# A change to a kernel

A Trainium2 kernel in Tile. Each change is traced through the code before it is run; then its result is given, and at the end why.

## The inputs

From the reference program:

~~~python
D_MODEL = 1024
BATCH = 1
SEQ = 1024
DEPTH = 2
GRID_W = 64
CTX_LEN = 256
N_MIXERS = 2
EPS = 1e-6
CHUNK = 128
A_WIDTH = 2 * D_MODEL
A_GROUPS = 8
A_GROUP_DIM = A_WIDTH // A_GROUPS
HEAD_DIM = 64
N_HEADS = D_MODEL // HEAD_DIM
N_KV_HEADS = 4
Q_PER_KV = N_HEADS // N_KV_HEADS
WINDOW = 128
BLOCK = 128
ROPE_THETA = 10000.0
N_FREQ = HEAD_DIM // 4
QKV_DIM = (N_HEADS + 2 * N_KV_HEADS) * HEAD_DIM
FFN_DIM = 2816
CONV_W = 3
N_LAYERS_A = (DEPTH + 1) // 2
N_LAYERS_B = DEPTH // 2
kernel_name = "hybrid_gmlp_swa_convglu_dit"
_drawn_inputs = setup_inputs
def setup_inputs(seed: int = 0) -> dict:
    key = jax.random.key(seed)
    ks = jax.random.split(key, 24)
    n = lambda k, shape: jax.random.normal(k, shape, jnp.float32)
    D, E, F = D_MODEL, A_WIDTH, FFN_DIM
    return {
        "x": n(ks[0], (BATCH, SEQ, D)),
        "c": n(ks[1], (BATCH, D)),
        "ctx": n(ks[2], (BATCH, CTX_LEN, D)),
        "c_ctx": n(ks[3], (D,)),
        "ada_w": n(ks[4], (DEPTH, D, 6 * D)) * (0.5 * D ** -0.5),
        "ada_b": n(ks[5], (DEPTH, 6 * D)) * 0.01,
        "norm_g": 1.0 + 0.05 * n(ks[6], (DEPTH, 4, D)),
        "a_w_in": n(ks[7], (N_LAYERS_A, D, 2 * E)) * D ** -0.5,
        "a_ln_g": 1.0 + 0.05 * n(ks[8], (N_LAYERS_A, E)),
        "a_ln_b": 0.02 * n(ks[9], (N_LAYERS_A, E)),
        "a_w_s": n(ks[10], (N_LAYERS_A, A_GROUPS, CHUNK, CHUNK)) * CHUNK ** -0.5,
        "a_b_s": 1.0 + 0.05 * n(ks[11], (N_LAYERS_A, A_GROUPS, CHUNK)),
        "a_w_out": n(ks[12], (N_LAYERS_A, E, D)) * E ** -0.5,
        "b_w_qkv": n(ks[13], (N_LAYERS_B, D, QKV_DIM)) * D ** -0.5,
        "b_b_qkv": 0.02 * n(ks[14], (N_LAYERS_B, QKV_DIM)),
        "b_sink": n(ks[15], (N_LAYERS_B, N_HEADS)),
        "b_w_o": n(ks[16], (N_LAYERS_B, N_HEADS * HEAD_DIM, D)) * (N_HEADS * HEAD_DIM) ** -0.5,
        "f_w_up": n(ks[17], (DEPTH, D, 2 * F)) * D ** -0.5,
        "f_conv_w": n(ks[18], (DEPTH, CONV_W, F)) * CONV_W ** -0.5,
        "f_conv_b": 0.02 * n(ks[19], (DEPTH, F)),
        "f_w_down": n(ks[20], (DEPTH, F, D)) * F ** -0.5,
    }
def setup_inputs(seed=0):
    import zlib
    import numpy as np
    out = dict(_drawn_inputs(seed))
    spreads = {}
    factors = {'a_ln_g': 5.141, 'a_ln_b': 8.0, 'a_b_s': 5.321, 'b_sink': 8.0, 'f_conv_b': 7.998}
    for name, (base, spread) in spreads.items():
        noise = np.random.default_rng([zlib.crc32(name.encode()), seed]).standard_normal(out[name].shape)
        drawn = base * np.exp(spread * noise) if base else spread * noise
        out[name] = __import__('jax').numpy.asarray(drawn.astype(out[name].dtype))
    for name, factor in factors.items():
        out[name] = (out[name] * factor).astype(out[name].dtype)
    return out
~~~

## The kernel

This version passes the check below. Parts that the changes do not touch are left out, as marked.

~~~python
from contextlib import ExitStack
import numpy as np
import concourse.bass as bass
import concourse.tile as tile
from concourse import mybir
from concourse.masks import make_identity
from concourse._compat import with_exitstack
F32 = mybir.dt.float32
F32R = mybir.dt.float32r
AF = mybir.ActivationFunctionType
ALU = mybir.AluOpType
P = 128
D = 1024
KD = D // P
SEQ = 1024
CTX = 256
E = 2048
FFN = 2816
NF = FFN // P
EPS = 1e-6
# ... lines 21 to 31 left out
):
# ... lines 33 to 45 left out
    V, S, G, T = Engine(nc.vector, "V"), Engine(nc.scalar, "S"), Engine(nc.gpsimd, "G"), Engine(nc.tensor, "T")
    Q = Engine(nc.sync, "Q")
    const = ctx.enter_context(tc.tile_pool(name="const", bufs=1))
    sb = ctx.enter_context(tc.tile_pool(name="sb", bufs=1))
    stage_pool = {}
    def open_pool(name):
        if stage_pool:
            stage_pool.pop("guard").__exit__(None, None, None)
        stage_pool["guard"] = tc.tile_pool(name=name, bufs=1, reuse_waits="tile")
# ... lines 55 to 57 left out
    dr = ctx.enter_context(tc.tile_pool(name="dr", bufs=1, space=bass.MemoryType.DRAM))
    uid = [0]
    def nm(s):
        uid[0] += 1
        return f"{s}_{uid[0]}"
    def t_raw():
        return sb.tile([P, 1024], F32, name=nm("raw"), tag="raw", bufs=3)
    def t_row(dt=F32, shape=(P, 1024)):
        return sb.tile(list(shape), dt, name=nm("row"), tag="row", bufs=10)
    def t_tmp(shape=(P, 648), dt=F32):
        return stage_pool["pool"].tile(list(shape), dt, name=nm("tmp"), tag="tmp", bufs=8)
    def t_big(shape, dt=F32R):
        return stage_pool["pool"].tile(list(shape), dt, name=nm("big"), tag="big", bufs=8)
    def t_act(shape=(P, 2, 644), dt=F32R):
        return stage_pool["pool"].tile(list(shape), dt, name=nm("act"), tag="act", bufs=6)
    def t_y(shape=(P, 5, 1024), dt=F32):
        return stage_pool["pool"].tile(list(shape), dt, name=nm("y"), tag="y", bufs=1)
    def t_acc():
        return stage_pool["pool"].tile([P, 1024], F32, name=nm("acc"), tag="acc", bufs=2)
    def t_gate():
        return sb.tile([P, 1024], F32, name=nm("gate"), tag="gate", bufs=2)
    def t_sm(w=2):
        return sb.tile([P, w], F32, name=nm("sm"), tag="sm", bufs=24)
    def t_w(tag, dt=F32R, shape=(P, 1024)):
        return sb.tile(list(shape), dt, name=nm(tag), tag=tag, bufs=4)
    def psA(shape=(P, 2, 512)):
        return ps.tile(list(shape), F32, name=nm("psA"), tag="psA", bufs=2)
    def psB(shape=(P, 512)):
        return ps.tile(list(shape), F32, name=nm("psB"), tag="psB", bufs=4)
    def wsplit(dview, a):
        raw = t_raw()
        Q.dma_start(raw.rearrange("p (a b) -> p a b", a=a), dview)
        hi, lo = t_w("wh"), t_w("wl")
# ... lines 91 to 98 left out
        T.matmul(p, wh, xh, start=first, stop=False)
        T.matmul(p, wh, xl, start=False, stop=False)
        T.matmul(p, wl, xh, start=False, stop=last)
    vec = lambda v: v.rearrange("(k p) -> k p", p=P)
    def load_rows(dviews):
        R = sum(v.shape[0] for v in dviews)
        rows = t_tmp((P, P))
# ... lines 106 to 110 left out
    def cols_of(rows, R, name, wide=False):
        p = psA((P, P)) if wide else psB((P, P))
        T.transpose(out=p[:, :R], in_=rows[:R, :], identity=ident[:R, :R])
# ... lines 114 to 119 left out
    ones_f = t_tmp((P, P))
    G.memset(ones_f, 1.0)
    S.copy(ones_r, ones_f)
    ones = ones_r.bitcast(F32)
    mhalf = const.tile([P, 1], F32, name="mhalf")
    G.memset(mhalf, -0.5)
    mone = const.tile([P, 2], F32, name="mone")
    G.memset(mone, -1.0)
# ... lines 128 to 132 left out
    slots = {}
    def mod_cols(l, m, s):
        if (l, m) not in slots:
            slots[(l, m)] = len(slots)
        return modc[:, slots[(l, m)], s, :]
    def finish_cols(l, m, s, p, ks):
        dst = mod_cols(l, m, s)[:, ks]
        V.tensor_tensor(out=dst, in0=p, in1=abcols[:, 48 * l + 8 * m:48 * l + 8 * m + 8][:, ks], op=ALU.add)
        if m in (1, 4):
# ... lines 142 to 149 stand in the diff
            for s, acc in zip(streams, accs):
                cc = ccols[:, 8 * s + k:8 * s + k + 1]
                if k == 0:
                    V.tensor_scalar(out=acc, in0=raw, scalar1=cc, scalar2=None, op0=ALU.mult)
                else:
                    V.scalar_tensor_tensor(out=acc, in0=raw, scalar=cc, in1=acc, op0=ALU.mult, op1=ALU.add)
            yield
        if m in (2, 5):
            bb, ng = t_row(), t_row()
            Q.dma_start(bb, ada_b[l, m * D:(m + 1) * D].partition_broadcast(P))
# ... lines 160 to 166 stand in the diff
                    hs = slice(h * 512, (h + 1) * 512)
                    p = psB()
                    T.matmul(p, ones_r, hi[:, hs], start=True, stop=False)
                    T.matmul(p, ones_r, lo[:, hs], start=False, stop=True)
                    V.tensor_tensor(out=g[:, hs], in0=p, in1=bb[:, hs], op=ALU.add)
                V.tensor_tensor(out=g, in0=g, in1=ng, op=ALU.mult)
                gates[(l, m, s)] = g
        else:
            for s, acc in zip(streams, accs):
                if (l, m) == (0, 0):
                    p = psB()
                    for k in range(KD):
                        T.matmul(p[:, k:k + 1], acc[:, k * P:(k + 1) * P], ones[:, 0:1], start=True, stop=True)
                    finish_cols(l, m, s, p[:, 0:KD], slice(0, KD))
                    continue
                tot = t_sm(KD)
                for q in range(2):
                    p = psB((P, 4, P))
                    for k in range(4):
                        kk = 4 * q + k
                        T.transpose(out=p[:, k, :], in_=acc[:, kk * P:(kk + 1) * P], identity=ident)
                    V.tensor_reduce(out=tot[:, 4 * q:4 * q + 4], in_=p, op=ALU.add, axis=mybir.AxisListType.X)
                finish_cols(l, m, s, tot, slice(0, KD))
        yield
    gates = {}
    def chain(*gens):
        for g in gens:
            yield from g
    def step(gen, n=1):
        for _ in range(n):
            next(gen, None)
    xs = [None] + [dr.tile([10 * P, D], F32, name=f"xs{i}") for i in range(1, 4)]
    xT = [dr.tile([P, KD, 10 * P], F32, name=f"xT{i}") for i in range(4)]
    vscr = [dr.tile([5 * P, E], F32, name=f"vscr{i}") for i in range(2)]
    qscr = dr.tile([SEQ, 2 * D], F32, name="qscr")
    qraw = dr.tile([3, P, 512], F32, name="qraw")
    oscr = dr.tile([P, KD, 2, SEQ], F32, name="oscr")
    actd = dr.tile([NF, P, SEQ], F32, name="actd")
    woscr = dr.tile([2, KD, P, 2, 512], F32, name="woscr")
    def src_row(stage, t):
        if stage == 0:
            return x_in[0, t * P:(t + 1) * P, :] if t < 8 else ctx_in[0, (t - 8) * P:(t - 7) * P, :]
# ... lines 209 to 215 stand in the diff
        S.activation(junk, src, AF.Square, accum_out=ss)
        G.tensor_scalar(out=ss, in0=ss, scalar1=1.0 / D, scalar2=EPS, op0=ALU.mult, op1=ALU.add)
        G.tensor_tensor(out=r, in0=ss, in1=mhalf, op=ALU.pow)
        return r
# ... lines 220 to 232 stand in the diff
    def hk(hb, z, k):
        if (z, k // 2) not in hb:
            hb[z, k // 2] = t_big((P, 2, 648))
        return hb[z, k // 2][:, k % 2, :]
    def build(hb, stage, l, mi, segs, zeros, W):
        tms = {}
        def load(k):
            tms[k] = t_tmp()
            for a, b in zeros:
                G.memset(tms[k][:, a:b], 0.0)
            for col, tok, n in segs:
                Q.dma_start(tms[k][:, col:col + n], xT[stage][:, k, tok:tok + n])
        load(0)
        load(1)
        yield
        for k in range(KD):
            if k + 2 < KD:
                load(k + 2)
            tm = tms.pop(k)
            for col, tok, n in segs:
                s = 0 if tok < SEQ else 1
                V.tensor_scalar(out=tm[:, col:col + n], in0=tm[:, col:col + n],
                                scalar1=mod_cols(l, mi + 1, s)[:, k:k + 1], scalar2=mod_cols(l, mi, s)[:, k:k + 1],
                                op0=ALU.mult, op1=ALU.add)
# ... lines 257 to 259 left out
    def halo(hb, xt, l, mi, c, col):
        tm = t_sm(KD)
        V.tensor_tensor(out=tm, in0=xt[:, :, c], in1=mod_cols(l, mi + 1, 0), op=ALU.mult)
        V.tensor_tensor(out=tm, in0=tm, in1=mod_cols(l, mi, 0), op=ALU.add)
# ... lines 264 to 266 left out
    def up_cols(p, w, hb, c0, hw, halves=(0, 1)):
        wh, wl = w
        for k in range(KD):
            for i, (a, z) in enumerate(((wh, 0), (wh, 1), (wl, 0))):
                b = hk(hb, z, k)
                for h in halves:
                    T.matmul(p[:, h, :hw], a[:, k, :], b[:, c0 + h * hw:c0 + (h + 1) * hw],
                             start=(k == 0 and i == 0), stop=(k == KD - 1 and i == 2))
    def wo_steps():
        for k in range(KD):
            raw = t_raw()
            Q.dma_start(raw, w_o[0, k * P:(k + 1) * P, :])
            hi, lo = t_w("wh"), t_w("wl")
            S.copy(hi, raw)
            V.tensor_sub(lo, raw, hi)
            for z, (w, eng) in enumerate(((hi, S), (lo, G))):
                eng.dma_start(woscr[:, k, :, z, :].rearrange("h p n -> p h n"),
                              w.bitcast(F32).rearrange("p (h n) -> p h n", h=2))
            yield
    active, mode = [], {"wide": False}
    def tick():
        for gen in list(active):
            if next(gen, 1):
                active.remove(gen)
    def flushes(wide=False):
        while active:
            mode["wide"] = wide
# ... lines 294 to 314 stand in the diff
        box = []
        def y():
            if not box:
                box.append(t_y())
            return box[0]
        return y
    def down_group(w, f0, nf, acts, joff, y, first, order, last=None, build=iter(()), mids=()):
        units = {}
        def get(h, u):
# ... lines 324 to 327 left out
        part = {}
        def mms(h, i, fs):
            if (h, i) not in part:
                part[(h, i)] = psB()
            j = joff[i]
            for f in fs:
                wh, wl = get(h, f // 2)
                ah, al = acts[f // 2]
                mm3(part[(h, i)], ah[:, f % 2, j:j + P], al[:, f % 2, j:j + P], wh[:, f % 2, :], wl[:, f % 2, :],
# ... lines 337 to 345 left out
        lead = {i: nf - 2 for i in order[:3]} if last is not None else {}
# ... lines 347 to 363 left out
    def finisher(stage, tiles, y, gate, order, on_flip=None):
# ... lines 365 to 421 left out
        hi, lo = t_w("wh"), t_w("wl")
# ... lines 423 to 426 left out
        raw, hi, lo = raws.pop((nb, u))
# ... lines 428 to 434 left out
        pt, tm = pts[k], t_tmp()
        gg, sh = mod_cols(0, 1, 0)[:, k:k + 1], mod_cols(0, 0, 0)[:, k:k + 1]
# ... lines 437 to 443 left out
        wh, wl = w0[0, k // 2]
# ... lines 445 to 450 left out
        T.transpose(out=p, in_=rows[:R, :], identity=ident[:R, :R])
# ... lines 452 to 460 left out
    b1 = AdaBlock(1, 1)
# ... lines 462 to 466 left out
        V.tensor_scalar(out=xn0[:, i, :], in0=xn0[:, i, :], scalar1=r, scalar2=None, op0=ALU.mult)
# ... lines 468 to 476 left out
    b2 = AdaBlock(2, 2)
# ... lines 478 to 596 left out
    def gmlp(si, hb, tiles, gate, extra, between, pre_last, on_flip=None, head=None):
        order = list(range(5))
        st = const.tile([P, 5, 24], F32, name=nm("st"))
# ... lines 600 to 632 left out
        G.tensor_scalar(out=rs, in0=mv[:, :, 1], scalar1=EPS, scalar2=None, op0=ALU.add)
        G.tensor_tensor(out=rs, in0=rs, in1=mhalf.to_broadcast([P, 5]), op=ALU.pow)
        V.scalar_tensor_tensor(out=nmr, in0=mv[:, :, 0], scalar=-1.0, in1=rs, op0=ALU.mult, op1=ALU.mult)
# ... lines 636 to 657 left out
        def s_part(f, wide=False):
# ... lines 659 to 662 left out
            if wide:
                pw = psA((P, 2, 2, 2 * P))
                pq = [pw[:, 0], pw[:, 1], psB((P, 2, 2 * P))]
            else:
                pq = [psB((P, 2, 2 * P)) for _ in range(3)]
# ... lines 668 to 688 left out
        groups = [(0, 2), (2, 4), (6, 4), (10, 6)]
# ... lines 690 to 711 left out
    def ffn(l, stage, hb, W, nb, tiles, joff, gate, extra, pre_last, n_extra=1):
        hw, nbh = W // 2, 1 if nb <= 512 else 2
        bw = nb // nbh
        halves = tuple(range(nbh))
        order = list(range(len(tiles)))
        y = lazy_y()
        groups = [4, 4, 4, 4, 6]
# ... lines 719 to 721 left out
        def ab(f, fi, acts):
            wa = w_cols(w_up[l], f * P)
            pa = psA()
            up_cols(pa, wa, hb, 0, hw)
            wb = w_cols(w_up[l], FFN + f * P)
# ... lines 727 to 730 left out
            cv = t_tmp()
            c = cv[:, 0:nb]
            G.tensor_scalar(out=c, in0=a[:, 2:2 + nb], scalar1=cw[:, NF + f:NF + f + 1],
                            scalar2=cols["cb", l][:, f:f + 1], op0=ALU.mult, op1=ALU.add)
            V.scalar_tensor_tensor(out=c, in0=a[:, 1:1 + nb], scalar=cw[:, f:f + 1], in1=c,
                                   op0=ALU.mult, op1=ALU.add)
            V.scalar_tensor_tensor(out=c, in0=a[:, 3:3 + nb], scalar=cw[:, 2 * NF + f:2 * NF + f + 1], in1=c,
                                   op0=ALU.mult, op1=ALU.add)
            S.activation(c, c, AF.Gelu_apprx_tanh)
            c2 = c.rearrange("p (a b) -> p a b", a=nbh)
            V.tensor_tensor(out=c2, in0=pb[:, 0:nbh, 0:bw], in1=c2, op=ALU.mult)
            if fi % 2 == 0:
                acts.append((t_act(), t_act()))
            ah, al = acts[-1]
            S.copy(ah[:, fi % 2, 0:nb], c)
            V.tensor_sub(al[:, fi % 2, 0:nb], c, ah[:, fi % 2, 0:nb])
        for gi, gn in enumerate(groups):
            acts, f0 = [], f
            for fi in range(gn):
                ab(f, fi, acts)
                f += 1
                step(extra, n_extra)
                if fi == 0 and pend:
                    pend.pop()()
            if gi < len(groups) - 1:
                pend.append(lambda f0=f0, gn=gn, acts=acts, gi=gi:
                            down_group(w_down[l], f0, gn, acts, joff, y, gi == 0, order))
# ... lines 758 to 764 stand in the diff
        pool = stage_pool["pool"]
        off = {n: 2 if n in ("a11", "a12") else 0 for n in COMBOS}
        HL = {}
        for n in COMBOS:
            for c in range(2):
# ... lines 770 to 827 stand in the diff
                            w_up[l][:, col:col + P].rearrange("(k p) n -> p k n", p=P))
            def pair(src, names):
                n = src.shape[-1]
                hi, lo = t_w("wh"), t_w("wl")
# ... lines 832 to 844 stand in the diff
            pair(t13[:, 0:1024], ("t1", "t3"))
            yield
# ... lines 847 to 924 stand in the diff
            V.scalar_tensor_tensor(out=c, in0=a[:, 0:N], scalar=cw[:, f:f + 1], in1=c, op0=ALU.mult, op1=ALU.add)
# ... lines 926 to 943 stand in the diff
        ks = list(range(n0, NF)) + list(range(n0))
        NL = 6
        def act_hl(k):
            raw = t_raw()
            Q.dma_start(raw, actd[k])
            hl = [pool.tile([P, 1024], F32R, name=nm("a" + z), tag="a" + z, bufs=8) for z in "hl"]
            split_into(hl, raw)
            return hl
# ... lines 952 to 962 stand in the diff
            banks = [pair[i // 2][:, i % 2, :] for i in range(4)] + [psB() for _ in range(4)]
            ws, hls = {}, {}
            def step_(n, i):
                (ah, al), (wh, wl) = hls[n], ws[n]
                tk = slice(i * P, (i + 1) * P)
                mm3(banks[i], ah[:, tk], al[:, tk], wh, wl, n == 0, n == NF - 1)
            def fetch(n):
                hls[n] = act_hl(ks[n])
                if n % 2 == 0:
                    raw = t_raw()
                    for j in range(2):
                        Q.dma_start(raw[:, j * 512:(j + 1) * 512],
                                    w_down[l][ks[n + j] * P:(ks[n + j] + 1) * P, h * 512:(h + 1) * 512])
                    hi, lo = t_w("wh"), t_w("wl")
                    split_into((hi, lo), raw)
                    for j in range(2):
                        ws[n + j] = hi[:, j * 512:(j + 1) * 512], lo[:, j * 512:(j + 1) * 512]
            nk = NF - NL if h == 1 else NF
# ... lines 981 to 984 left out
            for n in range(nk, NF):
                fetch(n)
            for i in range(8):
# ... lines 988 to 991 left out
                else:
                    xr = t_row()
                    Q.dma_start(xr[:, 0:1024], src_row(stage, i))
                    ss = finish(i, 1, banks[i], parts[i])
                    r = t_sm(1)
                    G.tensor_tensor(out=r, in0=ss, in1=mhalf, op=ALU.pow)
                    for q in range(2):
                        hs = slice(q * 512, (q + 1) * 512)
# ... lines 1000 to 1003 left out
    def gate_of(l, m):
        return lambda t: gates[(l, m, 0 if t < 8 else 1)]
    def flip0():
        xr = {}
# ... lines 1008 to 1053 left out
        G.tensor_tensor(out=w1[:, 0], in0=sv[:, :, 1, :], in1=Sb, op=ALU.mult)
        G.tensor_tensor(out=w1[:, 1], in0=sv[:, :, 0, :], in1=Sb, op=ALU.mult)
        Cc = rp[:, t, o:o + 32].unsqueeze(1).unsqueeze(1).to_broadcast([P, nh, 2, 32])
        V.tensor_tensor(out=dv, in0=sv, in1=Cc, op=ALU.mult)
        V.tensor_tensor(out=dv[:, :, 0, :], in0=dv[:, :, 0, :], in1=w1[:, 0], op=ALU.subtract)
        V.tensor_tensor(out=dv[:, :, 1, :], in0=dv[:, :, 1, :], in1=w1[:, 1], op=ALU.add)
# ... lines 1060 to 1082 left out
        V.tensor_tensor(out=w, in0=w, in1=bqk[:, blk * 512:(blk + 1) * 512], op=ALU.add)
# ... lines 1084 to 1093 left out
        for _ in range(n):
# ... lines 1095 to 1100 left out
    def qkv(hb, tiles, extra, after, park):
        blks = (2, 0, 1)
        nxt = w_rows(w_qkv[0], 0, 2 * 512)
        for bi, blk in enumerate(blks):
            idx = [i for i in range(5) if blk == 2 or tiles[i] < 8]
            pA = psA() if len(idx) > 4 else None
            pl = [psB() if n < 4 else pA[:, 0, :] for n in range(len(idx))]
            for u in range(4):
                wh, wl = nxt
                if u < 3:
                    nxt = w_rows(w_qkv[0], (u + 1) * 256, blk * 512)
                elif bi < 2:
                    nxt = w_rows(w_qkv[0], 0, blks[bi + 1] * 512)
                for k in range(2):
                    kk = 2 * u + k
                    for n, i in enumerate(idx):
                        hs = slice(i * P, (i + 1) * P)
                        mm3(pl[n], hk(hb, 0, kk)[:, hs], hk(hb, 1, kk)[:, hs], wh[:, k, :], wl[:, k, :],
                            kk == 0, kk == KD - 1)
                step(extra)
                run_post(2 if u == 3 else 1)
                after(bi, u)
            pair = None
            for n, i in enumerate(idx):
                if n % 2 == 0:
                    pair = t_act((P, 2, 512), F32)
                w = pair[:, n % 2, :]
                S.copy(w, pl[n])
                if park and bi == 2:
# ... lines 1130 to 1136 stand in the diff
        geo.append((k0, list(range(k0, k1 + 1)) + [8, 9]))
    qrows, qst, at = {}, {}, {}
    KH, KL = {}, {}
    def q_load(j, b):
        qr = t_row()
        Q.dma_start(qr, qscr[j * P:(j + 1) * P, b * 1024:(b + 1) * 1024])
        qrows[(j, b)] = qr
    def q_prep(j, g):
        pq = psB((P, 4, P))
        qr = qrows[(j, g // 2)]
        for h in range(4):
            c = (4 * (g % 2) + h) * P
            T.transpose(out=pq[:, h, :], in_=qr[:, c:c + P], identity=ident)
        qs = t_tmp((P, 4, P), F32R)
        S.copy(qs, pq)
        qst[(j, g)] = qs
    def build_k(t):
        p = psB((P, NKV, P))
        kd = kdup.pop(t)
        cs = slice(t * P, (t + 1) * P)
        for g in range(NKV):
            T.transpose(out=p[:, g, :], in_=kd[:, g].rearrange("p a b -> p (a b)"), identity=ident)
        for g in range(NKV):
            S.copy(KH[g][:, cs], p[:, g, :])
# ... lines 1161 to 1198 left out
    G.affine_select(out=mask, in_=mask, compare_op=ALU.is_ge, fill=BIG, base=0,
                    pattern=[[1, 384]], channel_multiplier=-1)
    G.affine_select(out=mask, in_=mask, compare_op=ALU.is_ge, fill=BIG, base=256,
                    pattern=[[-1, 384]], channel_multiplier=1)
# ... lines 1203 to 1206 left out
    V.tensor_scalar(out=nsnk, in0=snk, scalar1=-1.0, scalar2=None, op0=ALU.mult)
    pairs = [(j, g, pr) for j in range(8) for g in range(4) for pr in range(2)]
    HEAD = 2
    def softmax(Pt, mx, es, dn, h0, NK):
        G.tensor_tensor(out=es, in0=snk[:, h0:h0 + 2], in1=mx[:, 0:2], op=ALU.add)
        for h in range(2):
            S.activation(Pt[h][:, 0:NK], Pt[h][:, 0:NK], AF.Exp, bias=mx[:, h:h + 1], scale=-1.0,
                         accum_out=dn[:, h:h + 1])
        S.activation(es, es, AF.Exp)
        G.tensor_tensor(out=dn, in0=dn, in1=es, op=ALU.add)
        G.tensor_tensor(out=dn, in0=dn, in1=mone, op=ALU.pow)
# ... lines 1218 to 1222 left out
    def att_a(j, g, pr):
# ... lines 1224 to 1253 left out
        for h in range(2):
            V.tensor_tensor_reduce(out=Pt[h][:, 0:NL], in0=sl[:, h, 0:NL], in1=mk_, scale=1.0,
                                   scalar=nsnk[:, h0 + h:h0 + h + 1], op0=ALU.add, op1=ALU.min,
                                   accum_out=mx[:, 2 + h:3 + h])
# ... lines 1258 to 1260 left out
        at[(j, g, pr)] = Pt
# ... lines 1262 to 1277 left out
        at[(j, g, pr)] = (PTh, PTl)
# ... lines 1279 to 1308 left out
    def o_steps(tiles):
        nt = len(tiles)
        ys = [t_acc() for n in range(nt)]
# ... lines 1312 to 1314 left out
        def load(i):
            if i >= 2 * KD:
                return
            h, k = divmod(i, KD)
            w = t_w("wh", F32R, (P, 2, 512))
            Q.dma_start(w.bitcast(F32), woscr[h, k])
            wts[i] = w
            if k % kper == 0:
                oc = sb.tile([P, kper, 2, wd], F32R, name=nm("oc"), tag="raw", bufs=3)
                Q.dma_start(oc.bitcast(F32), oscr[:, k:k + kper, :, cols0:cols0 + wd])
# ... lines 1325 to 1328 left out
        yield
        for h in range(2):
            pacc = psA()
            for k in range(KD):
                load(h * KD + k + 2)
                w, oc = wts.pop(h * KD + k), ocs.pop(h * KD + k)
                for i in range(nt):
                    hs = slice(i * P, (i + 1) * P)
                    mm3(pacc[:, i, :], oc[:, 0, hs], oc[:, 1, hs], w[:, 0], w[:, 1],
                        k == 0, k == KD - 1)
                yield
# ... lines 1340 to 1346 stand in the diff
        if t == 4:
            halos.append(xt)
    LB, LC, LO = 2, 3, 2
    og = chain(*[o_steps(b) for b in ([0, 1], [2, 3], [4, 5])])
    done = 0
    sched = ((20, 36, 0, 19), (36, 52, 19, 19), (52, 66, 38, 19))
    def o_target(i):
        for a, b, lo, n in sched:
            if a <= i < b:
                return lo + n * (i - a + 1) // (b - a)
        return max([lo + n for a, b, lo, n in sched if b <= i], default=0)
    n_pairs = len(pairs)
    for i in range(n_pairs + LC):
# ... lines 1360 to 1383 left out
        while done < o_target(i):
            step(og)
            done += 1
        tick()
    while next(og, 1) is None:
        tick()
    def last_o():
        tiles = sorted(last_rows)
        acc = [psA() for _ in range(2)]
        for k in range(KD):
            raw = t_raw()
            Q.dma_start(raw, w_o[0, k * P:(k + 1) * P, :])
            hi, lo = t_w("wh"), t_w("wl")
            S.copy(hi, raw)
            V.tensor_sub(lo, raw, hi)
            for i, t in enumerate(tiles):
                oh, ol_ = last_rows[t]
                for h in range(2):
                    hs = slice(h * 512, (h + 1) * 512)
# ... lines 1403 to 1417 stand in the diff
_OUTS = [((1, 1024, 1024), 'float32')]
def _rope_table():
    n_freq = HD // 4
    pos = np.arange(SEQ)
    inv = (np.float32(10000.0) ** (-(np.arange(n_freq, dtype=np.float32) / np.float32(n_freq)))).astype(np.float32)
    row = (pos // 64).astype(np.float32)
    col = (pos % 64).astype(np.float32)
    ang = np.concatenate([row[:, None] * inv, col[:, None] * inv], axis=-1).astype(np.float32)
# ... lines 1426 to 1428 left out
def kernel(**inputs):
# ... lines 1430 to 1438 left out
    for name in _INS + ["rope"]:
        a = data[name]
        arrays[f"in_{name}_dram"] = a
        args.append(nc.dram_tensor(f"in_{name}_dram", a.shape, _mybir.dt.from_np(a.dtype), kind="ExternalInput").ap())
    for i, (shape, dtype) in enumerate(_OUTS):
        dt = _mybir.dt.from_np(_np.dtype(dtype))
        args.append(nc.dram_tensor(f"out_{i}_dram", shape, dt, kind="ExternalOutput").ap())
# ... lines 1446 to 1450 left out
~~~

## The check

Each version is built for the chip and then run in the instruction-level simulator with its race detector on. The run must end, and the outputs must be finite and agree with the reference within bounds. A version can fail by a data race, a semaphore race, a deadlock, NaN or inf, wrong values, a read of memory that it has not written, or a refusal by the build. The simulator fills memory that was never written with NaN and refuses most reads of bytes that still belong to an earlier tile. Tile gives a tile its slot at its first write; tiles of one tag take their slots in the order in which the code first writes them, while other ready work may be reordered; a deadlock over slots is found when the kernel is built.

## Change 1, to the kernel above

~~~diff
--- before.py
+++ after.py
@@ -142,8 +142,8 @@
             o = 32 * l + (0 if m == 1 else 16)
             V.scalar_tensor_tensor(out=dst, in0=dst, scalar=1.0, in1=ngcols[:, o:o + 8][:, ks],
                                    op0=ALU.add, op1=ALU.mult)
-    def ada_steps(l, m, streams):
-        accs = [t_acc() for _ in streams]
+    def ada_steps(l, m, streams, space=None):
+        accs = [(space or t_acc)() for _ in streams]
         for k in range(KD):
             raw = t_raw()
             Q.dma_start(raw, ada_w[l, k * P:(k + 1) * P, m * D:(m + 1) * D])
@@ -160,7 +160,7 @@
             Q.dma_start(ng, norm_g[l, 1 if m == 2 else 3].partition_broadcast(P))
             for s, acc in zip(streams, accs):
                 g = t_gate()
-                hi, lo = t_w("wh"), t_w("wl")
+                hi, lo = (t_row(F32R), t_row(F32R)) if space else (t_w("wh"), t_w("wl"))
                 S.copy(hi, acc)
                 V.tensor_sub(lo, acc, hi)
                 for h in range(2):
@@ -209,7 +209,10 @@
         return xs[stage][t * P:(t + 1) * P, :]
     nrst = [0]
     def rstd_of(src, spare=None):
-        junk = sb.tile([P, 1024], mybir.dt.bfloat16, name=nm("junk"), tag="junk", bufs=1) if spare else t_tmp((P, 1024), mybir.dt.bfloat16)
+        if spare is None:
+            junk = t_tmp((P, 1024), mybir.dt.bfloat16)
+        else:
+            junk = spare.bitcast(mybir.dt.bfloat16)[:, 0:1024]
         r = rstT[:, nrst[0]:nrst[0] + 1]
         nrst[0] += 1
         ss = t_sm(1)
@@ -220,13 +223,16 @@
     def normed(src, dst, spare=None):
         r = rstd_of(src, spare)
         G.tensor_scalar(out=dst, in0=src, scalar1=r, scalar2=0.0, op0=ALU.mult, op1=ALU.add)
-    def flip(stage, t, xn, wide=False):
+    def flip(stage, t, xn, wide=False, mod=None):
         xt = t_row(shape=(P, KD, P))
         pw = psA((P, KD, P)) if wide else None
         pq = [pw[:, 4 * q:4 * q + 4, :] if wide else psB((P, 4, P)) for q in range(2)]
         for k in range(KD):
             T.transpose(out=pq[k // 4][:, k % 4, :], in_=xn[:, k * P:(k + 1) * P], identity=ident)
-        for q in range(2):
+        for k in range(KD if mod else 0):
+            gg, sh = (mod_cols(mod[0], m, 0)[:, k:k + 1] for m in (mod[1] + 1, mod[1]))
+            S.activation(xt[:, k, :], pq[k // 4][:, k % 4, :], AF.Identity, bias=sh, scale=gg)
+        for q in range(0 if mod else 2):
             S.copy(xt[:, 4 * q:4 * q + 4, :], pq[q])
         S.dma_start(xT[stage][:, :, t * P:(t + 1) * P], xt)
         return xt
@@ -294,21 +300,45 @@
             tick()
             mode["wide"] = False
             yield
-    def post_norm(stage, t, y, gate, on_flip=None, spare=None):
+    def gated(p, gate, y, part, junk):
+        ss = t_sm(1)
+        S.activation(junk, p, AF.Square, accum_out=ss)
+        V.tensor_tensor(out=y, in0=p, in1=gate, op=ALU.mult)
+        G.tensor_scalar(out=ss, in0=ss, scalar1=1.0 / D, scalar2=part, op0=ALU.mult, op1=ALU.add)
+        return ss
+    def late_norm(stage, t, banks, gate, mod, on_flip):
         xr = t_row()
         Q.dma_start(xr, src_row(stage, t))
-        r = rstd_of(y, spare)
+        y = t_row()
+        ss = EPS
+        for h in range(2):
+            hs = slice(h * 512, (h + 1) * 512)
+            ss = gated(banks[h], gate[:, hs], y[:, hs], ss, y.bitcast(mybir.dt.bfloat16)[:, 1024 * h:1024 * h + 512])
+        yield 0
+        r = t_sm(1)
+        G.tensor_tensor(out=r, in0=ss, in1=mhalf, op=ALU.pow)
+        V.scalar_tensor_tensor(out=xr, in0=y, scalar=r, in1=xr, op0=ALU.mult, op1=ALU.add)
+        yield 0
+        normed(xr, y, y)
+        S.dma_start(xs[stage + 1][t * P:(t + 1) * P, :], xr)
+        yield 0
+        xt = flip(stage + 1, t, y, mode["wide"], mod)
+        on_flip(t, xt)
+    def post_norm(stage, t, y, gate, on_flip=None, spare=None, mod=None):
+        xr = t_row()
+        Q.dma_start(xr, src_row(stage, t))
+        r = rstd_of(y, t_row() if spare else None)
         yield 0
         scaled = V.scalar_tensor_tensor(out=y, in0=y, scalar=r, in1=gate, op0=ALU.mult, op1=ALU.mult)
         if stage != 2:
             tc.keep_in_program_order(scaled)
         V.tensor_tensor(out=xr, in0=xr, in1=y, op=ALU.add)
         yield 0
-        normed(xr, y, spare)
+        normed(xr, y, y if spare else None)
         S.dma_start(xs[stage + 1][t * P:(t + 1) * P, :], xr)
         yield 0
         yield 0
-        xt = flip(stage + 1, t, y, mode["wide"])
+        xt = flip(stage + 1, t, y, mode["wide"], mod)
         if on_flip:
             on_flip(t, xt)
     def lazy_y():
@@ -758,7 +788,7 @@
         down_group(w_down[l], f0, gn, acts, joff, y, False, order,
                    finisher(stage, tiles, y, gate, order), pre_last())
     COMBOS = ("a11", "a12", "s1", "s2", "s3", "s4", "a22")
-    def lat_ffn(l, stage, n0, halos, gate, between):
+    def lat_ffn(l, stage, n0, halos, gate, between, later):
         cw = cols["cw", l]
         cb = cols["cb", l]
         open_pool("up%d" % l)
@@ -770,58 +800,48 @@
                 HL[n, c] = [pool.tile([P, 2, 512 + off[n]], F32R, name=nm("cmb"), tag="cmb%d_%d%s%d" % (l, z, n, c),
                                       bufs=1) for z in range(2)]
         keep = pool.tile([P, NF], F32, name=nm("keep"), tag="keep", bufs=1)
+        steady = later(lambda: pool.tile([P, 1024], F32, name=nm("lacc"), tag="lacc", bufs=1))
         def t_s():
             return pool.tile([P, 512], F32, name=nm("s"), tag="s", bufs=2)
         def split_into(dst, src):
             S.copy(dst[0], src)
             V.tensor_sub(dst[1], src, dst[0])
+        A21 = [t_row(F32R, (P, 2, 2, 256)) for c in range(2)] if n0 else None
         def combine(g):
             for c in range(2):
-                rows = [t_row(shape=(P, 2, 2, 256)) for _ in range(4)]
-                a11, a21, a12, a22, s1, s2, s3, s4 = [r[:, i] for r in rows for i in range(2)]
-                for q, halves_ in enumerate(((a11, a21), (a12, a22))):
-                    for i, a in enumerate(halves_):
-                        tok = g * 512 + i * 256
-                        Q.dma_start(a, xT[stage][:, 4 * q + 2 * c:4 * q + 2 * c + 2, tok:tok + 256])
+                tt = [t_row(shape=(P, 2, 512)) for _ in range(2)]
+                for q in range(2):
+                    Q.dma_start(tt[q], xT[stage][:, 4 * q + 2 * c:4 * q + 2 * c + 2, g * 512:(g + 1) * 512])
                 yield
-                for q, halves_ in enumerate(((a11, a21), (a12, a22))):
-                    for i, a in enumerate(halves_):
-                        for kk in range(2):
-                            k = 4 * q + 2 * c + kk
-                            gg, sh = (mod_cols(l, m, 0)[:, k:k + 1] for m in (4, 3))
-                            if q:
-                                S.activation(a[:, kk, :], a[:, kk, :], AF.Identity, bias=sh, scale=gg)
-                            else:
-                                V.tensor_scalar(out=a[:, kk, :], in0=a[:, kk, :], scalar1=gg, scalar2=sh,
-                                                op0=ALU.mult, op1=ALU.add)
-                yield
+                (a11, a21), (a12, a22) = [(t[:, :, 0:256], t[:, :, 256:512]) for t in tt]
+                uw = [t_row(shape=(P, 2, 2, 256)) for _ in range(2)]
+                s1, s2, s3, s4 = [t[:, i] for t in uw for i in range(2)]
                 def put(n, src):
                     o = off[n] + g * 256
                     split_into([HL[n, c][z][:, :, o:o + 256] for z in range(2)], src)
                 put("a11", a11)
                 put("a12", a12)
+                if n0 and g == 0:
+                    split_into([A21[c][:, z] for z in range(2)], a21)
+                put("a22", a22)
+                yield
                 G.tensor_tensor(out=s1, in0=a21, in1=a22, op=ALU.add)
-                G.tensor_tensor(out=s2, in0=s1, in1=a11, op=ALU.subtract)
+                V.tensor_tensor(out=s2, in0=s1, in1=a11, op=ALU.subtract)
                 put("s2", s2)
                 G.tensor_tensor(out=s3, in0=a11, in1=a21, op=ALU.subtract)
+                put("s1", s1)
+                yield
                 put("s3", s3)
-                yield
-                put("s1", s1)
-                put("a22", a22)
-                G.tensor_tensor(out=s4, in0=a12, in1=s2, op=ALU.subtract)
+                V.tensor_tensor(out=s4, in0=a12, in1=s2, op=ALU.subtract)
                 put("s4", s4)
                 yield
         def edge(xt):
-            tm = t_sm(KD)
-            V.tensor_tensor(out=tm, in0=xt[:, :, 0], in1=mod_cols(l, 4, 0), op=ALU.mult)
-            V.tensor_tensor(out=tm, in0=tm, in1=mod_cols(l, 3, 0), op=ALU.add)
             for q, n in enumerate(("a11", "a12")):
                 for c in range(2):
-                    src = tm[:, 4 * q + 2 * c:4 * q + 2 * c + 2]
-                    both = src.unsqueeze(2).to_broadcast([P, 2, 2])
+                    both = xt[:, 4 * q + 2 * c:4 * q + 2 * c + 2, 0:1].to_broadcast([P, 2, 2])
                     V.tensor_copy(HL[n, c][0][:, :, 0:2], both)
                     V.tensor_sub(HL[n, c][1][:, :, 0:2], both, HL[n, c][0][:, :, 0:2])
-        def weights(f, out):
+        def weights(f, out, plain):
             wa, wb = t_raw(), t_raw()
             for w, col in ((wa, f * P), (wb, FFN + f * P)):
                 Q.dma_start(w.rearrange("p (a b) -> p a b", a=KD),
@@ -832,13 +852,20 @@
                 split_into((hi[:, 0:n], lo[:, 0:n]), src)
                 for i, name in enumerate(names):
                     out[name] = [t[:, i * 512:(i + 1) * 512].rearrange("p (k n) -> p k n", n=P) for t in (hi, lo)]
+            if plain:
+                pair(wa, ("b11", "b21"))
+                yield
+                pair(wb, ("b12", "b22"))
+                yield
+                return
             t13, t24 = t_row(), t_row()
             b11, b21, b12, b22 = wa[:, 0:512], wa[:, 512:1024], wb[:, 0:512], wb[:, 512:1024]
             t1, t3, t2, t4 = t13[:, 0:512], t13[:, 512:1024], t24[:, 0:512], t24[:, 512:1024]
             pair(wa, ("b11", "b21"))
             yield
-            for t, x, y_ in ((t1, b12, b11), (t2, b22, t1), (t4, b21, t2)):
-                G.tensor_tensor(out=t, in0=x, in1=y_, op=ALU.subtract)
+            G.tensor_tensor(out=t1, in0=b12, in1=b11, op=ALU.subtract)
+            G.tensor_tensor(out=t2, in0=b22, in1=t1, op=ALU.subtract)
+            V.tensor_sub(t4, b21, t2)
             pair(t24[:, 0:1024], ("t2", "t4"))
             yield
             G.tensor_tensor(out=t3, in0=b22, in1=b12, op=ALU.subtract)
@@ -847,78 +874,7 @@
             pair(b22, ("b22",))
             yield
         ahead = {}
-        def up(f, groups, nxt, fill=iter(())):
-            if not ahead:
-                ahead["W"] = {}
-                for _ in weights(f, ahead["W"]):
-                    pass
-            W = ahead.pop("W")
-            more = iter(())
-            if nxt is not None:
-                ahead["W"] = {}
-                more = weights(nxt, ahead["W"])
-            ng = len(groups)
-            n = 256 * ng
-            lead = 2 if groups == [0] else 0
-            c0 = 256 * groups[0]
-            def product(bank, a, b, fresh):
-                edge_ = lead if a in ("a11", "a12") else 0
-                for k in range(4):
-                    wh, wl = (W[b][z][:, k, :] for z in range(2))
-                    lo = c0 + off[a] - edge_
-                    xh, xl = (HL[a, k // 2][z][:, k % 2, lo:lo + n + edge_] for z in range(2))
-                    out = bank[:, 0:n + edge_]
-                    T.matmul(out, wh, xh, start=fresh and k == 0, stop=False, skip_group_check=True)
-                    T.matmul(out, wh, xl, start=False, stop=False, skip_group_check=True)
-                    T.matmul(out, wl, xh, start=False, stop=k == 3, skip_group_check=True)
-                step(fill)
-            def saved(bank, o=0):
-                s = t_s()[:, 0:n]
-                S.copy(s, bank[:, o:o + n])
-                return s
-            X = psB()
-            product(X, "a11", "b11", True)
-            s1 = saved(X, lead)
-            Y = psB()
-            product(Y, "s2", "t2", True)
-            N = 512 * ng
-            def halves(t):
-                return t.rearrange("p (g h n) -> p g h n", h=2, n=256)
-            def wide(t):
-                return t.rearrange("p (g n) -> p g n", n=256)
-            b = t_row()[:, 0:N]
-            b1, b2 = [halves(b)[:, :, h, :] for h in range(2)]
-            S.copy(b1, wide(Y[:, 0:n]))
-            G.tensor_tensor(out=b1, in0=b1, in1=wide(s1), op=ALU.add)
-            product(X, "a12", "b21", False)
-            a = t_row(shape=(P, 1028))
-            av = halves(a[:, 1:1 + N])
-            S.copy(av[:, :, 0, :], wide(X[:, lead:lead + n]))
-            if groups[0] == 0:
-                G.memset(a[:, 0:1], 0.0)
-            else:
-                G.tensor_copy(a[:, 0:1], keep[:, f:f + 1])
-            if groups[-1] == 1:
-                G.memset(a[:, 1 + N:2 + N], 0.0)
-            else:
-                S.copy(a[:, 1 + N:2 + N], X[:, 1:2])
-            product(Y, "s3", "t3", False)
-            S.copy(b2, wide(Y[:, 0:n]))
-            Z = psB()
-            step(more)
-            product(Z, "s1", "t1", True)
-            s5 = saved(Z)
-            step(more)
-            product(Y, "a22", "t4", False)
-            step(more)
-            V.tensor_tensor(out=av[:, :, 1, :], in0=wide(Y[:, 0:n]), in1=wide(s1), op=ALU.add)
-            if groups == [0]:
-                G.tensor_copy(keep[:, f:f + 1], a[:, N:N + 1])
-            G.tensor_tensor(out=s5, in0=s5, in1=s1, op=ALU.add)
-            product(Z, "s4", "b22", False)
-            step(more)
-            V.tensor_tensor(out=b2, in0=b2, in1=wide(s5), op=ALU.add)
-            V.tensor_tensor(out=b1, in0=wide(Z[:, 0:n]), in1=b1, op=ALU.add)
+        def conv_gate(f, a, N, b, where):
             c = t_row()[:, 0:N]
             G.tensor_scalar(out=c, in0=a[:, 1:1 + N], scalar1=cw[:, NF + f:NF + f + 1], scalar2=cb[:, f:f + 1],
                             op0=ALU.mult, op1=ALU.add)
@@ -926,18 +882,121 @@
             V.scalar_tensor_tensor(out=c, in0=a[:, 2:2 + N], scalar=cw[:, 2 * NF + f:2 * NF + f + 1], in1=c,
                                    op0=ALU.mult, op1=ALU.add)
             S.activation(c, c, AF.Gelu_apprx_tanh)
-            V.tensor_tensor(out=c, in0=c, in1=b, op=ALU.mult)
-            Q.dma_start(actd[f, :, 512 * groups[0]:512 * groups[0] + N], c)
+            cv = c.rearrange("p (h n) -> p h n", n=256) if len(b.shape) == 3 else c
+            V.tensor_tensor(out=cv, in0=cv, in1=b, op=ALU.mult)
+            Q.dma_start(actd[f, :, where:where + N], c)
+        def next_weights(nxt):
+            W = ahead.pop("W")
+            if nxt is None:
+                return W, iter(())
+            ahead["W"] = {}
+            return W, weights(nxt[0], ahead["W"], nxt[1] == "plain")
+        def up_plain(f, nxt, fill):
+            W, more = next_weights(nxt)
+            X, X2, pY = psB(), psB(), psA()
+            Y, Y2 = pY[:, 0, :], pY[:, 1, :]
+            for pair_, half in ((("b11", "b21"), X), (("b12", "b22"), Y)):
+                for q in range(2):
+                    for k in range(4):
+                        wh, wl = (W[pair_[q]][z][:, k, :] for z in range(2))
+                        c, kk = k // 2, k % 2
+                        first = HL["a11" if q == 0 else "a12", c]
+                        second = [A21[c][:, z] for z in range(2)] if q == 0 else [t[:, :, 0:256] for t in HL["a22", c]]
+                        lead = 2 if half is X else 0
+                        for out, src, lo, n in ((half[:, 0:256 + lead], first, 2 - lead, 256 + lead),
+                                                ((X2 if half is X else Y2)[:, 0:256], second, 0, 256)):
+                            st, sp = q == 0 and k == 0, q == 1 and k == 3
+                            xh, xl = (t[:, kk, lo:lo + n] for t in src)
+                            T.matmul(out, wh, xh, start=st, stop=False, skip_group_check=True)
+                            T.matmul(out, wh, xl, start=False, stop=False, skip_group_check=True)
+                            T.matmul(out, wl, xh, start=False, stop=sp, skip_group_check=True)
+                    step(fill)
+                    step(more)
+                if half is X:
+                    a = t_row(shape=(P, 1028))
+                    G.memset(a[:, 0:1], 0.0)
+                    S.copy(a[:, 1:257], X[:, 2:258])
+                    S.copy(a[:, 513:514], X[:, 1:2])
+                    S.copy(a[:, 257:513], X2[:, 0:256])
+                    G.tensor_copy(keep[:, f:f + 1], a[:, 512:513])
+            step(more, 9)
+            conv_gate(f, a, 512, pY[:, :, 0:256], 0)
+        def up(f, groups, nxt):
+            W, more = next_weights(nxt)
+            ng = len(groups)
+            n = 256 * ng
+            c0 = 256 * groups[0]
+            def product(bank, a, b, fresh):
+                for k in range(4):
+                    wh, wl = (W[b][z][:, k, :] for z in range(2))
+                    lo = c0 + off[a]
+                    xh, xl = (HL[a, k // 2][z][:, k % 2, lo:lo + n] for z in range(2))
+                    out = bank[:, 0:n]
+                    T.matmul(out, wh, xh, start=fresh and k == 0, stop=False, skip_group_check=True)
+                    T.matmul(out, wh, xl, start=False, stop=False, skip_group_check=True)
+                    T.matmul(out, wl, xh, start=False, stop=k == 3, skip_group_check=True)
+            N = 512 * ng
+            def halves(t):
+                return t.rearrange("p (g h n) -> p g h n", h=2, n=256)
+            def wide(t):
+                return t.rearrange("p (g n) -> p g n", n=256)
+            X, Y, Z = psB(), psB(), psB()
+            product(X, "a11", "b11", True)
+            s1 = t_s()[:, 0:n]
+            S.copy(s1, X[:, 0:n])
+            product(Y, "s2", "t2", True)
+            b = t_row()[:, 0:N]
+            b1, b2 = [halves(b)[:, :, h, :] for h in range(2)]
+            S.copy(b1, wide(Y[:, 0:n]))
+            G.tensor_tensor(out=b1, in0=b1, in1=wide(s1), op=ALU.add)
+            product(Z, "s1", "t1", True)
+            s5 = t_s()[:, 0:n]
+            S.copy(s5, Z[:, 0:n])
+            G.tensor_tensor(out=s5, in0=s5, in1=s1, op=ALU.add)
+            step(more)
+            product(Y, "s3", "t3", False)
+            S.copy(b2, wide(Y[:, 0:n]))
+            step(more)
+            product(X, "a12", "b21", False)
+            a = t_row(shape=(P, 1028))
+            av = halves(a[:, 1:1 + N])
+            S.copy(av[:, :, 0, :], wide(X[:, 0:n]))
+            if groups[0] == 0:
+                G.memset(a[:, 0:1], 0.0)
+            else:
+                G.tensor_copy(a[:, 0:1], keep[:, f:f + 1])
+            G.memset(a[:, 1 + N:2 + N], 0.0)
+            step(more)
+            product(Z, "s4", "b22", False)
+            V.tensor_tensor(out=b2, in0=b2, in1=wide(s5), op=ALU.add)
+            V.tensor_tensor(out=b1, in0=wide(Z[:, 0:n]), in1=b1, op=ALU.add)
+            step(more, 9)
+            product(Y, "a22", "t4", False)
+            V.tensor_tensor(out=av[:, :, 1, :], in0=wide(Y[:, 0:n]), in1=wide(s1), op=ALU.add)
+            conv_gate(f, a, N, b, 512 * groups[0])
         for _ in combine(0):
             step(between, 2)
         if n0:
             edge(halos[0])
         fill = chain(between, combine(1))
-        jobs = [(f, [0]) for f in range(n0)] + [(f, [0, 1]) for f in range(n0, NF)] + [(f, [1]) for f in range(n0)]
-        for (f, groups), nxt in zip(jobs, jobs[1:] + [(None, None)]):
-            if groups != [0]:
+        halfs = [(f, "g1") for f in range(n0)]
+        jobs = [(f, "plain") for f in range(n0)]
+        for n, f in enumerate(range(n0, NF)):
+            jobs.append((f, "full"))
+            if n % 3 == 2 and halfs:
+                jobs.append(halfs.pop(0))
+        first = weights(jobs[0][0], ahead.setdefault("W", {}), n0 > 0)
+        for _ in first:
+            pass
+        for (f, how), nxt in zip(jobs, jobs[1:] + [None]):
+            if how == "plain":
+                up_plain(f, nxt, fill)
+                continue
+            if fill is not None:
                 step(fill, 100)
-            up(f, groups, nxt[0], fill)
+                fill = None
+            up(f, [1] if how == "g1" else [0, 1], nxt)
+            step(steady)
         open_pool("down%d" % l)
         pool = stage_pool["pool"]
         y = pool.tile([P, 8, 1024], F32, name=nm("y"), tag="y", bufs=1)
@@ -952,11 +1011,7 @@
         def finish(t, h, p, part):
             hs = slice(h * 512, (h + 1) * 512)
             junk = pool.tile([P, 512], mybir.dt.bfloat16, name=nm("junk"), tag="junk", bufs=2)
-            ss = t_sm(1)
-            S.activation(junk, p, AF.Square, accum_out=ss)
-            V.tensor_tensor(out=y[:, t, hs], in0=p, in1=gate(t)[:, hs], op=ALU.mult)
-            G.tensor_scalar(out=ss, in0=ss, scalar1=1.0 / D, scalar2=part, op0=ALU.mult, op1=ALU.add)
-            return ss
+            return gated(p, gate(t)[:, hs], y[:, t, hs], part, junk)
         parts = {}
         for h in range(2):
             pair = [psA() for _ in range(2)]
@@ -1130,7 +1185,7 @@
                     S.dma_start(qraw[tiles[i] - 5], w)
                 else:
                     posts.append(lambda t=tiles[i], blk=blk, w=w: qkv_post(t, blk, w))
-    g1gen = chain(flushes(True), ada_steps(1, 2, (0,)), ada_steps(1, 5, (0,)))
+    g1gen = chain(flushes(True), ada_steps(1, 2, (0,)))
     geo = []
     for j in range(8):
         k0, k1 = max(j - 1, 0), min(j + 1, 7)
@@ -1340,7 +1395,7 @@
             for i in range(nt):
                 S.copy(ys[i][:, h * 512:(h + 1) * 512], pacc[:, i, :])
         for i in range(nt):
-            active.append(post_norm(2, tiles[i], ys[i], gates[(1, 2, 0)], on_flip=on4, spare=tiles[0] >= 4))
+            active.append(post_norm(2, tiles[i], ys[i], gates[(1, 2, 0)], on_flip=on4, spare=tiles[0] >= 4, mod=(1, 3)))
             yield
     halos = []
     def on4(t, xt):
@@ -1403,15 +1458,13 @@
                     mm3(acc[h][:, i, :], oh[:, k, :], ol_[:, k, :], hi[:, hs], lo[:, hs], k == 0, k == KD - 1)
             tick()
             yield
-        ys = [t_row() for _ in tiles]
         for i, t in enumerate(tiles):
-            for h in range(2):
-                S.copy(ys[i][:, h * 512:(h + 1) * 512], acc[h][:, i, :])
-            active.append(post_norm(2, t, ys[i], gates[(1, 2, 0)], on_flip=on4, spare=True))
+            active.append(late_norm(2, t, [acc[h][:, i, :] for h in range(2)], gates[(1, 2, 0)], (1, 3), on4))
+            yield
     tail = last_o()
     while not halos:
         step(tail)
-    lat_ffn(1, 3, 5, halos, gate_of(1, 5), chain(tail, flushes(True)))
+    lat_ffn(1, 3, 5, halos, gate_of(1, 5), chain(tail, flushes(True)), lambda space: ada_steps(1, 5, (0,), space))
     stage_pool["guard"].__exit__(None, None, None)
 _INS = ['x', 'c', 'ctx', 'c_ctx', 'ada_w', 'ada_b', 'norm_g', 'a_w_in', 'a_ln_g', 'a_ln_b', 'a_w_s', 'a_b_s',
         'a_w_out', 'b_w_qkv', 'b_b_qkv', 'b_sink', 'b_w_o', 'f_w_up', 'f_conv_w', 'f_conv_b', 'f_w_down']
~~~

### Trace

1. Inventory of the hunks.
 - `ada_steps` gains `space`, with `hi, lo` from tag "row" when it is set.
 - `rstd_of` takes a tile as junk space. The "junk" tag of `sb` goes.
 - `flip` gains `mod` and evacuates PSUM through eight scaled activations.
 - `gated` and `late_norm` are new. `post_norm` passes `mod`, a junk row, then `y`.
 - `lat_ffn` gains `later`, tag "lacc", `A21`, shorter `combine`, `edge` on modulated data, plain weights, `conv_gate`, `up_plain`, a reordered `up` and a new job list.
 - `finish` calls `gated`. `g1gen` drops `ada_steps(1, 5, ...)`. `last_o` feeds PSUM banks to `late_norm`.

2. `space`: does the accumulator exist in the right pool? `later(lambda: pool.tile(...))` makes a generator whose body starts at the first `step(steady)`, in the up stage, before `pool` is rebound. One stream takes one tile of tag "lacc", bufs=1. `jobs` holds 5 plain, 17 full and 5 "g1" (inserted at n = 2, 5, 8, 11, 14), so `steady` is stepped 22 times. The ninth `next` sets `gates[(1, 5, 0)]`, before `open_pool("down1")`. The reader, `gate(t)` in `finish`, comes later; "gate" has two slots, and the other holds (1,2,0).

3. `rstd_of`: is junk over live data? In `post_norm` the first call gets a fresh row. The second gets `y`, whose value was consumed by `V.tensor_tensor(out=xr, in0=xr, in1=y...)`; then G overwrites all of `y`. These are tracked overlaps in one tile. With `spare` False it passes None, and `t_tmp` is used as before. A bf16 view of 1024 floats has 2048 elements, so `[:, 0:1024]` fits.

4. `late_norm`: for h=0 junk is bytes 0 to 1023 of `y`, and the product writes bytes 0 to 2047; for h=1 junk starts at byte 2048 and the product covers 2048 to 4095. So no junk lands on the other half's product. The sum is EPS + sq0/D + sq1/D. `xr = y*r + xr` with `y = p*gate` equals the old (p·r)·gate + x. S and V both read the bank `acc[h][:, i, :]`; the PSUM page of the Trainium skill calls two engines in one bank × quadrant a collision, but Tile serialises a same-bank pair within a tensor.

5. Are both "psA" slots stuck? `acc` holds two. `last_o` has 8 + 2 yields, and `late_norm` takes 4 ticks in `flushes`. `combine(0)` has 4 yields per c, 8 in all, with `step(between, 2)`: 16 steps, at least 14 needed. So `gated` and the wide flips are emitted before `up_plain` asks for `pY`. Flips of tiles 4 and 5 inside `last_o` see mode wide False and use "psB". Tokens 768 to 1023 of `xT[3]` are therefore also written before `combine(1)` loads 512 to 1023.

6. `flip` with `mod=(1, 3)`: the generator yields m=4 for `gg`, m=3 for `sh`, matching the old `(4, 3)`. Who writes these columns before tile 0's flip? The `ada_steps` for (1,3) and (1,4) stand in left-out lines. `g1gen`, built before attention, listed only m = 2 and 5 as outstanding, which suggests the others come earlier, but the printed lines do not show it. This remains open.

7. `edge`: `xt` of tile 4 is now modulated, and the two removed `tm` operations go with it. `xt[:, ..., 0:1].to_broadcast([P, 2, 2])` is [P,2,1] widened. Consistent.

8. `combine`, c=0, g=0: `tt[q]` loads k = 4q+2c and +1, 512 tokens; a11 and a12 are tokens 0–255, a21 and a22 are 256–511, as before. s1=a21+a22, s2=s1−a11, s3=a11−a21, s4=a12−s2 are unchanged. `A21` is written only at g=0 and read only by plain jobs. At g=1 `put` writes columns 258 to 513 of a11, while plain reads 0 to 257.

9. `up_plain`, f=0: X gets a11·b11 then a12·b21 over columns 0 to 257, start only at q=0, k=0. X2, Y and Y2 are separate 2 KiB banks, so no `start` clears another group's bits. `a[:, 1:257]` takes X[2:258], `a[:, 257:513]` takes X2, `a[:, 513]` takes X[1], token 512's value. `keep` takes a[:, 512], token 511. Y with lead 0 reads from column 2. `conv_gate` views c as 2×256 against `pY[:, :, 0:256]`: one PSUM input, one SBUF input, legal on VectorE.

10. `up`: were the Strassen sums kept? Y = s2·t2, copied to b1 with s1 added; plus s3·t3, copied to b2; plus a22·t4, added to s1 for the second half of a. Z = s1·t1, then s4·b22; b1 += Z, b2 += s5, where s5 = Z + s1 was taken first. Each matches the old expression; b2's read of Y precedes a22's accumulation. The "g1" edges are `keep` on the left and zero on the right.

11. Does tag "wh" (4 slots) deadlock? In a full job all four weight tiles are live at the first `step(more)`. The new `hi` waits for a slot that s3·t3 frees; that product needs only `S.copy(b1, ...)`, emitted earlier. The second waits for a12·b21, the third for s4·b22, the fourth for a22·t4; none needs an S or V result emitted after the blocked copy. No cycle. Using "row" for the gate's `hi, lo` keeps `steady` out of this chain. Plain jobs hold 2 and prefetch into the rest.

12. Tag "row" (10 slots): the halo tile, 2 of `A21`, 4 of `combine` and 4 of the two `late_norm` reach 11 if all overlap. Can that lock? `late_norm` runs from `gated` to its transposes without new rows, so its rows free by themselves; the halo row frees through `edge`, which needs no row. `A21` waits on plain jobs, needing a and c besides combine's 4: 8. It drains. Tag "s": the next job's s1 takes the slot s5 leaves.

13. Space: in the up pool "lacc" adds 4096 bytes, 119136 to 123232, while `sb` loses 2048. A stage with tmp, big, act, y and acc sums to 121792 and lived with the 2048, 123840, if one pool holds all five. The totals of constants are left out; net growth is 2 KiB.

14. Weighing. No fault follows from the printed lines. The riskiest new access is the flip's read of `mod_cols(1, 4, 0)` and `mod_cols(1, 3, 0)` during attention; its writers are unprinted, supported only by `g1gen`'s short list. Next is the 2 KiB of space. The riskiest access that does close is plain's use of X columns 0 to 257, closed by `lo` = 2 − lead against `off` = 2. The forecast is a pass.

Verdict before the run: it passes the check (chance of passing: 83 in 100).

### Result

The version passed the check. It also gave the right result on a Trainium2 chip.

## Why change 1 passed

A near version deadlocked:

~~~text
DeadlockException: Deadlock detected!
Tile wh_3696_23348 (needed by I-23350, InstTensorCopy from kernel.py::41) is waiting for a slot of tag 'wh' of pool 'sb' (bufs=4); all of that tag's slots are held by wh_3683_23260, wh_3685_23280, wh_3688_23301, wh_3690_23319.
Tile raw_3727_23545 (needed by I-23547, InstDMACopy from kernel.py::41) is waiting for a slot of tag 'raw' of pool 'sb' (bufs=3); all of that tag's slots are held by raw_3706_23408, raw_3707_23409, raw_3726_23544.
If the tiles on a line above must be live at the same time, raise bufs= for their tag or give some of them another tag.
  line 1497, in kernel: with _tile.TileContext(nc) as tc:
~~~

From that version to this one (the hunks that bear on the fault; 8 others are left out):

~~~diff
--- before.py
+++ after.py
@@ -161,5 +161,5 @@
             for s, acc in zip(streams, accs):
                 g = t_gate()
-                hi, lo = t_w("wh"), t_w("wl")
+                hi, lo = (t_row(F32R), t_row(F32R)) if space else (t_w("wh"), t_w("wl"))
                 S.copy(hi, acc)
                 V.tensor_sub(lo, acc, hi)
~~~

The riskiest place is `step(steady)` after an `up` job: the next job's weights then hold all four "wh" slots. On its ninth step `steady` builds the gate, and `hi, lo = (t_row(F32R), t_row(F32R)) if space else (t_w("wh"), t_w("wl"))` takes rows instead.

The near version took "wh" there. Counting `nm` calls fits this: wh_3683, wh_3685, wh_3688 and wh_3690 are one job's `pair` tiles, and wh_3696 is the gate's `hi`. Those four free only through the next job's products. The first goes into X, a "psB" tile first written after the gate's two `psB()` tiles, which need `hi`. By the stated rule that tiles of one tag are first written in code order, X cannot pass them, so the ring closes. The message names only "wh" and "raw"; the "psB" link is likely, read from the code.

raw_3727 is the consequence: raw_3706 and raw_3707, the following job's `wa` and `wb`, cannot be split behind wh_3696.

In the kernel before the change, `ada_steps(1, 5, (0,))` ran in `g1gen`, away from this weight prefetch. The version passed the check and, separately, was right on a chip.

The trace in hindsight. The forecast was right. Step 11 decided it: "Using "row" for the gate's `hi, lo` keeps `steady` out of this chain". It never followed the alternative: four held "wh" tiles, with the gate's "psB" tiles ahead of X.

Step 5 is false in "at least 14 needed": 10 yields plus 4 ticks make 14 the most, since `while not halos` may already have stepped `tail`.

Step 12 left out the two flips' `xt` rows and `steady`'s four rows `bb`, `ng`, `hi`, `lo`. Step 14 ranked the `mod_cols` read riskiest and missed the slot cycle.

Steps 6 and 13 rested on left-out lines; the pass settles both, the columns' writers and the space.

To carry over. When a generator is moved between jobs that prefetch all slots of a tag, check whether it takes that tag too, and whether the holders' readers need another tag's tile that is first written after the generator's own.
